# Multi-stage network: token mixers, mixture-of-experts, attention and feed-forward layers over 512 tokens

A Trainium2 kernel in raw Bass, and a series of changes to it. Each change is traced through the code, then its result is given.

The kernel carries a 512 by 1024 activation `X` through the stages in `STAGES`, with each engine's instructions issued by hand. An `Engine` object counts that engine's completions on one semaphore; `did` returns a token and `wait` makes an engine wait for it. `Banks` hands out the eight PSUM banks in rotation, and PE waits for the token in `banks.free` before it reuses one. `Weights` streams weight units into four raw buffers and splits all but those added with `split=False` into `hi` and `lo` parts for PE in six slots. In `attention`, `run` pipelines the jobs through `scores`, `turn` and `values`, with four `PB` buffers guarded by `r_p` and two `PTB` buffers guarded by `r_pt`.

## The inputs

The reference program's inputs, by name, type and shape:

~~~text
x: float32 [1, 512, 1024]
norm_mix_g: float32 [2, 1024]
norm_ffn_g: float32 [2, 1024]
norm_final_g: float32 [1024]
ab_w_in: float32 [1, 1024, 2560]
a_ln_g: float32 [1, 512]
a_ws: float32 [1, 4, 128, 128]
a_ws_b: float32 [1, 4, 128]
b_conv_w: float32 [1, 3, 512]
ab_w_out: float32 [1, 1024, 1024]
c_w_in: float32 [1, 1024, 2048]
c_conv_w: float32 [1, 4, 1024]
c_conv_b: float32 [1, 1024]
c_w_a: float32 [1, 8, 128, 128]
c_b_a: float32 [1, 1024]
c_w_x: float32 [1, 8, 128, 128]
c_b_x: float32 [1, 1024]
c_lambda: float32 [1, 1024]
c_w_out: float32 [1, 1024, 1024]
moe_w_rg: float32 [2, 1024, 4]
moe_b_rg: float32 [2, 4]
moe_w_re: float32 [2, 1024, 32]
moe_b_re: float32 [2, 32]
moe_w_gate: float32 [2, 32, 1024, 512]
moe_w_up: float32 [2, 32, 1024, 512]
moe_w_down: float32 [2, 32, 512, 1024]
ln1_g_2: float32 [2, 1024]
w_in_2: float32 [2, 1024, 2724]
fgate_b_2: float32 [2, 4]
lam_q1_2: float32 [2, 64]
lam_k1_2: float32 [2, 64]
lam_q2_2: float32 [2, 64]
lam_k2_2: float32 [2, 64]
diff_norm_g_2: float32 [2, 128]
q_norm_g_2: float32 [2, 256]
w_uq_2: float32 [2, 256, 384]
kv_norm_g_2: float32 [2, 128]
w_ukv_2: float32 [2, 128, 512]
w_o_2: float32 [2, 1024, 1024]
ln2_g_2: float32 [2, 1024]
w_up_2: float32 [2, 1024, 5632]
conv_w_2: float32 [2, 3, 5632]
conv_b_2: float32 [2, 5632]
w_down_2: float32 [2, 2816, 1024]
final_g_2: float32 [1024]
~~~

## The kernel

This version passes the check below. Parts that the changes do not touch are left out, as marked.

~~~python
import math
from contextlib import ExitStack
import numpy as np
import concourse.bass as bass
from concourse import mybir
F32 = mybir.dt.float32
F32R = mybir.dt.float32r
BF16 = mybir.dt.bfloat16
I32 = mybir.dt.int32
ALU = mybir.AluOpType
ACT = mybir.ActivationFunctionType
AX = mybir.AxisListType.X
P = 128
T = 512
NT = T // P
D = 1024
KD = D // P
NE = 32
CAP = 64
EPS = 1e-6
NEG = -1e30
UNIT = 2048
NRAW = 4
NSPLIT = 6
NOVER = T // CAP - 1
LAG = 3
BLOCKS = (3, 0, 2, 1)
PACK = [
    ("norm_mix_g", 16), ("b_conv_w", 12), ("a_ws_b", 4), ("c_conv_w", 32), ("c_conv_b", 8),
    ("c_b_a", 8), ("c_b_x", 8), ("c_lambda", 8), ("ln1_g_2", 16), ("ln2_g_2", 16), ("conv_w_2", 264),
    ("conv_b_2", 88), ("q_norm_g_2", 4), ("kv_norm_g_2", 2),
]
PCOL = {}
for _name, _n in PACK:
    PCOL[_name] = sum(n for _, n in PACK[:len(PCOL)])
NPACK = sum(n for _, n in PACK)
CONST = [
    ("ident", 128), ("tri", 128), ("trii", 128), ("ones", 128), ("mask", 512), ("dist", 512), ("fold", CAP), ("cos", 64),
    ("sin", 64), ("iota", CAP), ("iota32", 32), ("thr", NOVER), ("pri4", 4), ("pri8", 8), ("sel", 512),
]
CCOL = {}
for _name, _n in CONST:
    CCOL[_name] = sum(n for _, n in CONST[:len(CCOL)])
NCONST = sum(n for _, n in CONST)
INS = [
# ... lines 46 to 50 left out
class Engine:
    def __init__(self, nc, eng, name):
        self.e = eng
        self.sem = nc.alloc_semaphore("s_" + name)
        self.n = 0
        self.seen = {}
    def now(self):
        return (self.sem, self.n)
    def did(self, ins):
        ins.then_inc(self.sem, 1)
        self.n += 1
        return (self.sem, self.n)
    def wait(self, *tokens):
        for sem, n in tokens:
            if n > self.seen.get(id(sem), 0):
                self.seen[id(sem)] = n
                self.e.wait_ge(sem, n)
class Banks:
    def __init__(self, nc):
        self.t = [nc.alloc_psum_tensor(f"ps{i}", [P, 512], F32) for i in range(8)]
        self.free = [()] * 8
        self.i = 7
    def take(self, pe):
        self.i = (self.i + 1) % 8
        pe.wait(*self.free[self.i])
        return self.i, self.t[self.i]
class Unit:
    def __init__(self, key, parts, split, pool):
        self.key, self.parts, self.split, self.pool = key, parts, split, pool
        self.raw = self.width = self.arrived = None
        self.halves, self.slots, self.taken = [], [], ()
class Weights:
    def __init__(self, nc, SP, S, V, G):
        self.SP, self.S, self.V, self.G = SP, S, V, G
        self.raw = [nc.alloc_sbuf_tensor(f"raw{i}", [P, UNIT], F32) for i in range(NRAW)]
        self.hi = [nc.alloc_sbuf_tensor(f"whi{i}", [P, UNIT // 2], F32R) for i in range(NSPLIT)]
        self.lo = [nc.alloc_sbuf_tensor(f"wlo{i}", [P, UNIT // 2], F32R) for i in range(NSPLIT)]
        self.sem = [nc.alloc_semaphore(f"s_raw{i}") for i in range(NRAW)]
# ... lines 89 to 92 left out
        self.n_loaded = self.n_taken = self.n_filled = self.n_split = 0
    def add(self, key, parts, split=True, pool=(False, True)):
        self.plan.append(Unit(key, parts, split, pool))
    def fill(self):
        while True:
            while self.n_loaded < len(self.plan) and self.raw_free[self.n_loaded % NRAW] is not None:
                self.load(self.plan[self.n_loaded])
            if self.n_filled == len(self.plan) or self.plan[self.n_filled].raw is None:
                return
            u = self.plan[self.n_filled]
            if not u.split:
                u.halves = [(self.raw[u.raw], None, (u.arrived,))]
            elif self.split_free[self.n_split % NSPLIT] is None:
                return
            else:
                self.split(u)
            if not u.split or len(u.halves) == 2:
                self.n_filled += 1
# ... lines 111 to 121 left out
    def split(self, u):
# ... lines 123 to 127 left out
        L = self.G if u.pool[h] else self.V
        L.wait(th, u.arrived, *self.split_free[j])
        tl = L.did(L.e.tensor_tensor(lo, raw, hi.bitcast(F32), ALU.subtract))
        u.halves.append((hi, lo, (th, tl)))
        u.slots.append(j)
        u.taken += (tl,)
        self.split_free[j] = None
        if h == 1:
            self.raw_free[u.raw] = u.taken
    def take(self, key):
        self.fill()
        u = self.plan[self.n_taken]
        assert u.key == key, (u.key, key)
        self.n_taken += 1
        return u
    def done(self, u, h, token):
        if u.split:
            self.split_free[u.slots[h]] = (token,)
        else:
            self.raw_free[u.raw] = (token,)
        self.fill()
def build(nc, A, pack, const, out, cap=CAP):
    with ExitStack() as ctx:
        ctx.enter_context(nc.allow_non_contiguous_dma(reason="small rows"))
        program(nc, A, pack, const, out)
def program(nc, A, pack, const, out):
    PE = Engine(nc, nc.tensor, "pe")
    V = Engine(nc, nc.vector, "dve")
    S = Engine(nc, nc.scalar, "act")
    G = Engine(nc, nc.gpsimd, "pool")
    SP = Engine(nc, nc.sync, "sp")
    banks = Banks(nc)
    W = Weights(nc, SP, S, V, G)
    dve, act, pool, pe = nc.vector, nc.scalar, nc.gpsimd, nc.tensor
    def sb(name, shape, dt=F32):
        return nc.alloc_sbuf_tensor(name, shape, dt)
    X = sb("X", [P, NT, D])
    CT = sb("CT", [P, NCONST])
    PK = sb("PK", [P, NPACK])
    SM = sb("SM", [P, 192])
    XR = sb("XR", [P, 4, 2])
# ... lines 169 to 171 left out
    AT = sb("AT", [P, 16])
    sb_cum = sb("sb_cum", [P, 80])
    LS = sb("LS", [P, 4])
    ONE = sb("ONE", [P, 2])
# ... lines 176 to 178 left out
    def at(off, *dims, dt=F32):
        count[0] += 1
        assert base + 4 * (off + int(np.prod(dims))) <= nc.sbuf_usable_end, (off, dims)
        return nc.alloc_sbuf_tensor_at(f"w{count[0]}_{off}", [P, *dims], dt, offset=base + 4 * off)
    def f32(ap):
        return ap.bitcast(F32)
    HTH = at(0, KD, T, dt=F32R)
    HTL = at(4096, KD, T, dt=F32R)
    def cst(name):
        w = dict(CONST)[name]
        return CT[:, CCOL[name]:CCOL[name] + w]
    def col(name, i):
        return PK[:, PCOL[name] + i:PCOL[name] + i + 1]
    def cols(name, i, n):
        return PK[:, PCOL[name] + i:PCOL[name] + i + n]
    def join(*engines):
        for e in (PE, V, S, G):
            e.wait(*(o.now() for o in (PE, V, S, G)))
# ... lines 197 to 199 left out
    s_in = nc.alloc_semaphore("s_in")
    s_x = [nc.alloc_semaphore(f"s_x{c}") for c in range(NT)]
    s_c = nc.alloc_semaphore("s_c")
    for c in range(NT):
        nc.sync.dma_start(X[:, c, :], A["x"][0, P * c:P * c + P]).then_inc(s_x[c], 16)
    x_written = [(s, 16) for s in s_x]
    nc.scalar.dma_start(CT[:, :], const).then_inc(s_c, 16)
    nc.scalar.dma_start(PK[:, :], pack).then_inc(s_c, 16)
    smalls = [(fgB[:, :, :], A["fgate_b_2"].partition_broadcast(P)), (dnB[:, :, :], A["diff_norm_g_2"].partition_broadcast(P)),
              (rbB[:, :, 0:4], A["moe_b_rg"].partition_broadcast(P)),
              (rbB[:, :, 4:36], A["moe_b_re"].partition_broadcast(P))]
    for dst, src in smalls:
        nc.scalar.dma_start(dst, src).then_inc(s_in, 16)
    for e in (PE, V, G):
        e.wait((s_c, 32), (s_in, 16 * len(smalls)))
    upcoming, loaded = [], {}
    squared = [None] * NT
    def rstd(src, n, width, scratch_out, at):
        for i in range(n):
            t = S.did(act.activation(scratch_out(i), src(i), ACT.Square, accum_out=SM[:, at + i:at + i + 1]))
        return root(at, n, width, t)
    def root(at, n, width, t):
        V.wait(t)
        t = V.did(dve.tensor_scalar(SM[:, at:at + n], SM[:, at:at + n], 1.0 / width, EPS, ALU.mult, ALU.add))
# ... lines 224 to 229 left out
    def square(c, src, width, at, ready):
        S.wait(*ready, *junk_free)
        junk_free[:] = [S.did(act.activation(junk[:, 0:width], src, ACT.Square, accum_out=SM[:, at + c:at + c + 1]))]
        return junk_free[0]
    def load_sqrt():
        S.wait(*one_ready)
        one_ready[:] = [S.did(act.activation(ONE[:, 1:2], ONE[:, 0:1], ACT.Sqrt))]
    def square_x(c):
        if squared[c] is None:
            squared[c] = square(c, X[:, c, :], D, 0, [x_written[c]])
# ... lines 240 to 248 left out
    def split_out(hi, lo, bank, gain, t):
        S.wait(t)
        t = S.did(act.activation(hi, bank, ACT.Copy if gain is None else ACT.Identity,
                                 scale=1.0 if gain is None else gain))
        V.wait(t)
        if gain is None:
            return V.did(dve.tensor_tensor(lo, bank, f32(hi), ALU.subtract))
        return V.did(dve.scalar_tensor_tensor(lo, bank, gain, f32(hi), ALU.mult, ALU.subtract))
    def to_features(src, nk, dst, gain, ready, rows=P, lo=None):
        PE.wait(*ready)
        done = []
# ... lines 260 to 280 left out
    def hth(k):
        return HTH[:, k, :]
    def htl(k):
        return HTL[:, k, :]
    def norm_features(gain, xn):
        ts = norm_x(lambda c: V.did(dve.tensor_scalar(xn[:, c, :], X[:, c, :], SM[:, c:c + 1], None, ALU.mult)))
        return to_features(lambda c, k: xn[:, c, P * k:P * k + P], KD, hth, gain, ts, lo=htl)
    def plan_cols(key, w, c0, n, order=(0, 1)):
        for j, u in enumerate(order):
            W.add((key, j), [(4, n, w[512 * u:512 * u + 512, c0:c0 + n].rearrange("(k p) n -> p k n", p=P))])
    def dense(key, ks, outs, width, a, evac, ready, feature=False, between=None):
        bs = [banks.take(PE) for _ in outs]
        steps = [(ui, nk // 2, h) for ui, nk in enumerate(ks) for h in range(2)]
# ... lines 294 to 324 left out
    HALF = (4, 4)
    ALL4 = (0, 1, 2, 3)
    H = (hth, htl)
    def scopy(dst, src, t, func=ACT.Copy, **kw):
        S.wait(t)
        return S.did(act.activation(dst, src, func, **kw))
    def plan_out(key, w, order=(0, 1)):
        for n in range(2):
            plan_cols((key, n), w, 512 * n, 512, order)
    def add_to_x(n, last=False):
        def evac(c, bank, t):
            V.wait(t)
            x = X[:, c, 512 * n:512 * n + 512]
            t = x_written[c] = V.did(dve.tensor_tensor(x, bank[:, :], x, ALU.add))
            if last:
                square_x(c)
            return t
        return evac
    def last_product(*tokens):
        S.wait(*tokens)
        for f in upcoming:
            f()
        load_sqrt()
    def project_out(key, a, ready, between=None):
        used = (V.now(), PE.now())
        for n in range(2):
            if n:
                last_product(*used)
            dense((key, n), HALF, ALL4, 512, a, add_to_x(n, n == 1), ready, between=None if n else between)
    def log_sigmoid(dst, src, z, s, q, ready):
        V.wait(*ready)
        t = V.did(dve.tensor_scalar(z, src, -1.0, None, ALU.mult))
# ... lines 357 to 382 left out
    def plan_ab():
        for s in (2, 3, 4, 1, 0):
            plan_cols(("ab", s), A["ab_w_in"][0], 512 * s, 512)
        plan_out("abo", A["ab_w_out"][0], order=(1, 0))
    def mixer_ab():
        U = at(8192, 4, 512)
        VV = at(10240, 4, 512)
        GB = at(12288, 4, 512)
        GC = at(14336, 4, 512)
        CV = at(16384, 4, 512)
        YA = at(18432, 4, 512)
        WS = at(20480, 4, 128)
        WT = at(20992, 4, 128)
        lnB = at(21504, 512)[:, :]
        XN = at(12288, 4, 1024)
        s_ws = nc.alloc_semaphore("s_ws")
        nc.scalar.dma_start(WS[:, :, :], A["a_ws"][0].rearrange("h t s -> t h s")).then_inc(s_ws, 16)
        nc.scalar.dma_start(lnB, A["a_ln_g"][0].partition_broadcast(P)).then_inc(s_ws, 16)
        hready = norm_features(lambda k: col("norm_mix_g", k), XN)
        G.wait((s_ws, 32))
# ... lines 403 to 408 left out
        def ev2(m, bank, t):
            V.wait(t, tg)
            return V.did(dve.tensor_tensor(GC[:, m, :], bank[:, :], GC[:, m, :], ALU.mult))
        dense(("ab", 4), HALF, ALL4, 512, H, ev2, hready, True)
        V.wait(V.now())
        YCH = at(12288, 4, 512, dt=F32R)
        YCL = at(14336, 4, 512, dt=F32R)
# ... lines 416 to 436 left out
        def ev(c, bank, t):
            S.wait(t)
            t = S.did(act.activation(VV[:, c, :], bank[:, :], ACT.Gelu_apprx_tanh, accum_out=SM[:, 8 + c:9 + c]))
            tv.append(t)
            return t
        dense(("ab", 1), HALF, ALL4, 512, H, ev, hready)
# ... lines 443 to 446 left out
        for c in range(NT):
            tc.append(V.did(dve.tensor_scalar(VV[:, c, :], VV[:, c, :], SM[:, 8 + c:9 + c], None, ALU.subtract)))
        for c in range(NT):
            t = square(c, VV[:, c, :], 512, 12, [tc[c]])
        root(12, NT, 512, t)
        V.wait((s_ws, 32))
        for c in range(NT):
            vdone = V.did(dve.scalar_tensor_tensor(VV[:, c, :], VV[:, c, :], SM[:, 12 + c:13 + c], lnB,
                                                   ALU.mult, ALU.mult))
        uready = []
        def ev_u(c, bank, t):
            uready.append(scopy(U[:, c, :], bank[:, :], t, ACT.Gelu_apprx_tanh))
            return uready[-1]
        dense(("ab", 0), HALF, ALL4, 512, H, ev_u, hready)
        PE.wait(tw, vdone)
        V.wait(*uready)
        for h in range(4):
            b, bank = banks.take(PE)
            t = PE.did(pe.matmul(bank[:, :].rearrange("p (a b) -> p a b", a=4), WT[:, h, :], VV[:, :, P * h:P * h + P],
                                 start=True, stop=True))
            V.wait(t)
            ty = V.did(dve.scalar_tensor_tensor(YA[:, :, P * h:P * h + P], bank[:, :].rearrange("p (a b) -> p a b", a=4),
                                                col("a_ws_b", h), U[:, :, P * h:P * h + P], ALU.add, ALU.mult))
            banks.free[b] = (ty,)
        def transposes(ui):
            if ui == 1:
                yconv.extend(to_features(lambda c, k: YA[:, c, P * k:P * k + P], 4, hth, None, [ty], lo=htl))
# ... lines 474 to 483 left out
    def mixer_rglru():
        XC = at(8192, 8, 512)
        RB = at(12288, 8, 512)
        IB = at(16384, 8, 512)
        XT = at(20480, 4, 512)
        GT = [at(22528, 4, 512), XT]
        AA = at(8192, 8, 512)
        YH = at(8192, 8, 512, dt=F32R)
        YL = at(16384, 8, 512, dt=F32R)
# ... lines 493 to 517 left out
        def gelu_part(s):
            def ev(o, bank, t):
                S.wait(*((q_read[4 + o],) if s else ()))
                return scopy(GT[s][:, o, :], bank[:, :], t, ACT.Gelu_apprx_tanh)
            dense(("gt", s), HALF, ALL4, 512, H, ev, hready, True)
            return S.now()
# ... lines 524 to 578 left out
        def rows(w, u):
            return [(4, 512, w[512 * u:512 * u + 512].rearrange("(k p) n -> p k n", p=P))]
# ... lines 581 to 590 left out
    def load_moe(layer):
        gB = at(20480, 1024)
        WR = at(21504, KD, 36)
        s_wr = nc.alloc_semaphore(f"s_wr{layer}")
        nc.scalar.dma_start(gB[:, :], A["norm_ffn_g"][layer].partition_broadcast(P)).then_inc(s_wr, 16)
        nc.scalar.dma_start(WR[:, :, 0:4], A["moe_w_rg"][layer].rearrange("(k p) n -> p k n", p=P)).then_inc(s_wr, 16)
        nc.scalar.dma_start(WR[:, :, 4:36], A["moe_w_re"][layer].rearrange("(k p) n -> p k n", p=P)).then_inc(s_wr, 16)
        loaded["moe", layer] = gB, WR, s_wr
    def moe(layer):
        HB = [at(2048 * j, 4, 1024, dt=BF16) for j in range(3)]
        HF = at(8192, 4, 1024)
        HTF = at(12288, KD, T)
# ... lines 603 to 606 left out
        CB = at(7168, 3, P, dt=BF16)
# ... lines 608 to 621 left out
        L = at(R0, 4, 36)[:, :, :]
        GE = at(R0 + 144, 4, 4)[:, :, :]
        G1 = at(R0 + 160, 4, 4)[:, :, :]
        TM = at(R0 + 176, 4, 32)[:, :, :]
        ES = at(R0 + 304, 4, 8)[:, :, :]
# ... lines 627 to 630 left out
        MASK = at(R0 + 464, 4, 32, dt=BF16)[:, :, :]
        CNT = at(7360, 32)[:, :]
        CMP = at(7392, 32, NOVER)[:, :, :]
        K0 = 6720
        SID = at(K0, 4, 32)[:, :, :]
        GATE = at(K0 + 128, 4, 32)[:, :, :]
        OE = at(K0 + 256, 32)[:, :]
        OS = at(K0 + 288, 32)[:, :]
        ON = at(K0 + 320, 32)[:, :]
        OH = at(K0 + 352, 32)[:, :]
        scs = at(K0 + 384, 16, 4)
        sc = [scs[:, i, :] for i in range(16)]
        BC = scs[:, 12, 0:1]
        GP = [scs[:, 13, 0:2], scs[:, 14, 0:2]]
        GC_ = [scs[:, 13, 2:3], scs[:, 14, 2:3]]
        EI = XR[:, 2 * layer, 0:1].bitcast(I32)
        NI = XR[:, 2 * layer + 1, 0:1].bitcast(I32)
        PE.wait((s_wr, 48), *hready)
        b, bank = banks.take(PE)
        for c in range(NT):
            for k in range(KD):
# ... lines 652 to 654 left out
        def v(ins):
            t = V.did(ins)
            V.wait(t)
            return t
        def bc(a, shape, axis):
            return a.unsqueeze(axis).to_broadcast(shape)
        V.wait(t)
        t = v(dve.tensor_tensor(L, bank[:, 0:144].rearrange("p (a b) -> p a b", a=4),
                                bc(rbB[:, layer, :], [P, 4, 36], 1), ALU.add))
        banks.free[b] = (t,)
        gl, el = L[:, :, 0:4], L[:, :, 4:36]
        gm, gs, gp, vm, m1, m2, ed, p1, p2 = sc[:9]
        def first_max(dst, src, m, pri, n, tmp):
            v(dve.tensor_reduce(m, src, AX, ALU.max))
            v(dve.tensor_tensor(tmp, src, bc(m, [P, 4, n], 2), ALU.is_equal))
            v(dve.tensor_tensor(tmp, tmp, bc(pri, [P, 4, n], 1), ALU.mult))
            v(dve.tensor_reduce(vm, tmp, AX, ALU.max))
            return v(dve.tensor_tensor(dst, tmp, bc(vm, [P, 4, n], 2), ALU.is_equal))
# ... lines 673 to 679 left out
        def by_group(a):
            return a.rearrange("p c (g e) -> p c g e", g=4)
# ... lines 682 to 713 left out
        def blocks():
            t = v(dve.tensor_copy(CNT, counts[1][:, 128:160]))
            v(dve.tensor_tensor(CMP, bc(CNT, [P, 32, NOVER], 2), bc(cst("thr"), [P, 32, NOVER], 1), ALU.is_gt))
            v(dve.tensor_reduce(ON, CMP, AX, ALU.add))
            v(dve.tensor_tensor_scan(OE, cst("ones")[:, 0:32], ON, 0.0, ALU.mult, ALU.add))
            v(dve.tensor_tensor(OS, OE, ON, ALU.subtract))
            v(dve.tensor_copy(NI, OE[:, 31:32]))
            return t, v(dve.memset(BC, 0.0))
        SEL = [at(16384, 4, P, dt=BF16), at(16640, 4, P, dt=BF16)]
        ST = [at(17408, 512, dt=F32R), at(17920, 512, dt=F32R)]
        XG = [at(8192, 2, 8, P, dt=F32R), at(10240, 2, 8, P, dt=F32R)]
        YH = [at(12288, 1024, dt=F32R), at(14336, 1024, dt=F32R)]
        YL = [at(13312, 1024, dt=F32R), at(15360, 1024, dt=F32R)]
        TG = [at(18432, 512), at(18944, 512)]
        TU = [at(19456, 512), at(19968, 512)]
        HS = [at(20480, 4, 64), at(20736, 4, 64)]
        HD = [at(20992, 4, 64), at(21248, 4, 64)]
        HDT = [at(21504, 4, 128, dt=F32R), at(22016, 4, 128, dt=F32R)]
        YT = [at(22528, 512), at(23040, 512)]
        YF = at(23552, 1024)
# ... lines 734 to 741 left out
        def one_hot(p):
            u = p % 2
            V.wait(*r_sel[u])
            return V.did(dve.tensor_tensor(SEL[u][:, :, :].rearrange("p c (e s) -> p c e s", e=2),
                                           cst("iota").unsqueeze(1).unsqueeze(1).to_broadcast([P, 4, 2, CAP]),
                                           SID[:, :, 2 * p:2 * p + 2].unsqueeze(3).to_broadcast([P, 4, 2, CAP]),
                                           ALU.is_equal))
        def gather(p, j, ready):
# ... lines 750 to 767 left out
            for e in range(2):
                tl = V.did(dve.tensor_tensor(dst[:, e, :, CAP:P], src[:, e, :, :], f32(dst[:, e, :, 0:CAP]),
                                             ALU.subtract))
            banks.free[b] = (tl,)
            return [th, tl]
        def slots(p, ready):
# ... lines 774 to 781 left out
                              start=(c == 0), stop=(c == NT - 1))
            t = PE.did(i)
            r_sel[u] = (t,)
            S.wait(t, *r_st[u])
            ts = S.did(act.activation(ST[u][:, :], bb[:, 0:512], ACT.Copy))
            V.wait(ts, *r_gp[u])
            V.did(dve.tensor_reduce(GC_[u][0:64, :], bank[0:64, 256:259], AX, ALU.add))
            t = V.did(dve.tensor_reduce(GC_[u][64:128, :], bank[64:128, 259:262], AX, ALU.add))
            banks.free[b] = (t,)
            return ts, t
        def expand(kind, e, between):
            b, bank = banks.take(PE)
            xg = XG[e // 2 % 2]
            for s_ in range(4):
                if s_ % 2 == 0:
                    unit = W.take((kind, layer, e, s_ // 2))
                hi, lo, there = unit.halves[s_ % 2]
                PE.wait(*there)
                hi, lo = (w.rearrange("p (k n) -> p k n", k=2) for w in (hi, lo))
                for k in range(2):
                    x = xg[:, e % 2, 2 * s_ + k, :]
                    pe.matmul(bank[:, :], x, hi[:, k, :], start=(s_ == 0 and k == 0), stop=False)
                    ins = pe.matmul(bank[:, :], x, lo[:, k, :], start=False, stop=(s_ == 3 and k == 1))
                t = PE.did(ins)
                W.done(unit, s_ % 2, t)
                if s_ == 1:
                    between()
            return b, bank, t
        def evacuate(dst, b, bank, t, free):
            S.wait(t, *free)
            t = S.did(act.activation(dst[:, :], bank[:, :], ACT.Copy))
            banks.free[b] = (t,)
            return t
# ... lines 815 to 835 left out
        def contract(e, ready, between):
# ... lines 837 to 854 left out
            for n in range(2):
                b, bank = bs[n]
                S.wait(t, *r_yt[n])
                ta = S.did(act.activation(YT[n][0:64, :], bank[64:128, :], ACT.Copy))
                V.wait(ta, *r_yf[0])
                ty = V.did(dve.tensor_tensor(YF[64 * h:64 * h + 64, 512 * n:512 * n + 512], bank[0:64, :],
                                             YT[n][0:64, :], ALU.add))
                r_yt[n] = banks.free[b] = (ty,)
                out_.append(ty)
            return out_
        def weigh(p, ready, tgate):
            u = p % 2
            S.wait(tgate, *ready, *r_y[u])
            ta = S.did(act.activation(YH[u][:, :], YF[:, :], ACT.Identity, scale=GC_[u]))
            V.wait(ta)
            t = V.did(dve.scalar_tensor_tensor(YL[u][:, :], YF[:, :], GC_[u], f32(YH[u][:, :]), ALU.mult, ALU.subtract))
            r_yf[0] = (t,)
            r_gp[u] = (t,)
            return t
        def combine(t_, ready, c):
            PE.wait(*ready)
            for n in range(2):
                b, bank = banks.take(PE)
                for u in range(2):
                    s_ = ST[u][:, P * c:P * c + P]
                    pe.matmul(bank[:, :], s_, YH[u][:, 512 * n:512 * n + 512], start=(u == 0), stop=False)
                    i = pe.matmul(bank[:, :], s_, YL[u][:, 512 * n:512 * n + 512], start=False, stop=(u == 1))
                t = PE.did(i)
                banks.free[b] = (add_to_x(n, t_ == NE // 4 - 1 and n == 1)(c, bank, t),)
            if c == NT - 1:
                for u in range(2):
# ... lines 886 to 949 left out
        SELO = at(16384, 4, P, dt=BF16)
        SGO = at(16896, 4, P)
        STO = at(17408, 512)
        XGO = at(8192, 8, 64)
        WO = at(10240, 4096)
        YO = at(14336, 1024)
        HG = at(18432, 512)
        HDO = at(18944, 512)
        HDTO = at(20480, 4, 64)
        TM = at(21504, 4, 32)[:, :, :]
        wg, wu, wd = A["moe_w_gate"][layer], A["moe_w_up"][layer], A["moe_w_down"][layer]
        with nc.If(nblocks > 0):
            s_w, s_l = s_loop_w, s_loop
            nc.sync.wait_ge(*PE.now())
            with nc.Fori(0, nblocks):
                n = [0]
                def step(eng, ins):
                    ins.then_inc(s_l, 1)
                    n[0] += 1
                    return n[0]
                def after(eng):
                    eng.wait_ge(s_l, n[0])
                def vs(ins):
                    step(dve, ins)
                    after(dve)
                vs(dve.tensor_scalar(OH, OS, BC, None, ALU.is_le))
                vs(dve.tensor_scalar(ON, OE, BC, None, ALU.is_gt))
                vs(dve.tensor_tensor(OH, OH, ON, ALU.mult))
                vs(dve.tensor_tensor(ON, OH, cst("iota32"), ALU.mult))
                vs(dve.tensor_reduce(sc[9][:, 0:1], ON, AX, ALU.add))
                vs(dve.tensor_copy(EI, sc[9][:, 0:1]))
                after(nc.sync)
                e = nc.sync.value_load(EI[0:1, 0:1], min_val=0, max_val=NE - 1)
                loads = [0]
                def fetch(wsrc, kk):
                    after(nc.sync)
                    src = wsrc[bass.ds(e, 1)].rearrange("e (k p) n -> p (e k) n", p=P)
                    nc.sync.dma_start(WO[:, :].rearrange("p (k n) -> p k n", k=kk), src).then_inc(s_w, 16)
                    loads[0] += 16
                fetch(wg, KD)
                vs(dve.tensor_tensor(ON, OH, OS, ALU.mult))
                vs(dve.tensor_reduce(sc[9][:, 1:2], ON, AX, ALU.add))
                vs(dve.tensor_tensor(sc[9][:, 2:3], sc[9][:, 1:2], BC, ALU.subtract))
                vs(dve.tensor_scalar(sc[9][:, 2:3], sc[9][:, 2:3], float(CAP), float(-CAP), ALU.mult, ALU.add))
                for src, dst, off in ((SID, sc[10], sc[9][:, 2:3]), (GATE, sc[11], None)):
                    vs(dve.tensor_tensor(TM, src, bc(OH, [P, 4, 32], 1), ALU.mult))
                    vs(dve.tensor_reduce(dst, TM, AX, ALU.add))
                    if off is not None:
                        vs(dve.tensor_scalar(dst, dst, off, None, ALU.add))
                for c in range(NT):
                    vs(dve.tensor_scalar(SELO[:, c, 0:CAP], cst("iota"), sc[10][:, c:c + 1], None, ALU.is_equal))
                    vs(dve.tensor_scalar(SGO[:, c, 0:CAP], SELO[:, c, 0:CAP], sc[11][:, c:c + 1], None, ALU.mult))
                after(pe)
                for kk in range(KD):
                    for c in range(NT):
                        for q, part in enumerate(HB):
                            i = pe.matmul(banks.t[0][:, CAP * kk:CAP * kk + CAP], part[:, c, P * kk:P * kk + P],
                                          SELO[:, c, 0:CAP], start=(c == 0 and q == 0), stop=(c == NT - 1 and q == 2))
                for c in range(NT):
                    i = pe.transpose(banks.t[1][0:CAP, P * c:P * c + P], SGO[:, c, 0:CAP], ident)
                step(pe, i)
                after(dve)
# ... lines 1012 to 1036 left out
                for m in range(2):
                    for k in range(4):
                        i = pe.matmul(banks.t[5 + m][0:CAP, :], HDTO[:, k, :], w[:, k, 512 * m:512 * m + 512],
                                      start=(k == 0), stop=(k == 3))
                step(pe, i)
                after(dve)
                for m in range(2):
                    vs(dve.tensor_copy(YO[0:CAP, 512 * m:512 * m + 512], banks.t[5 + m][0:CAP, :]))
                for c in range(NT):
                    after(pe)
                    for m in range(2):
                        i = pe.matmul(banks.t[2 * (c % 2) + m][:, :], STO[0:CAP, P * c:P * c + P],
                                      YO[0:CAP, 512 * m:512 * m + 512], start=True, stop=True)
                    step(pe, i)
                    after(dve)
                    for m in range(2):
                        x = X[:, c, 512 * m:512 * m + 512]
                        vs(dve.tensor_tensor(x, banks.t[2 * (c % 2) + m][:, :], x, ALU.add))
                vs(dve.tensor_scalar(BC, BC, 1.0, None, ALU.add))
                nc.all_engine_barrier(sems_to_clear=range(s_loop.num, s_loop.num + 2))
        join()
    s_loop = nc.alloc_semaphore("s_loop")
    s_loop_w = nc.alloc_semaphore("s_loop_w")
    def plan_att(i):
        w = A["w_in_2"][i]
        plan_cols(("mla", i), w, 2308, 416)
        plan_cols(("dq", i), w, 772, 512)
        W.add(("up", i), [(2, 384, A["w_uq_2"][i].rearrange("(k p) n -> p k n", p=P)),
                          (1, 512, A["w_ukv_2"][i].rearrange("(k p) n -> p k n", p=P))], split=False)
        for key, c0, n in (("dk", 1284, 512), ("dv", 1796, 512), ("fv", 512, 260), ("fqk", 0, 512)):
            plan_cols((key, i), w, c0, n)
        plan_out(("atto", i), A["w_o_2"][i])
    def load_att(i):
        LQ = at(24192, 4, 64)
        s_lq = nc.alloc_semaphore(f"s_lq{i}")
        for j, nm in enumerate(("lam_q1_2", "lam_k1_2", "lam_q2_2", "lam_k2_2")):
            nc.scalar.dma_start(LQ[:, j, :], A[nm][i].partition_broadcast(P)).then_inc(s_lq, 16)
        loaded["att", i] = LQ, s_lq
    def attention(i):
        O = at(8192, 4, 1024)
        XN = at(8192, 4, 1024)
        PBT = at(12288, LAG + 1, 512)
        PB = [PBT[:, j, :] for j in range(LAG + 1)]
        PTT = at(14336, 2, 512)
        PTB = [PTT[:, j, :] for j in range(2)]
        BT = at(15360, 2, 512)
        VM = O[:, :, 0:256]
        Q1 = O[:, :, 256:640]
        K1 = O[:, :, 640:1024].rearrange("p c (h n) -> p c h n", h=4)
        CTT = at(12288, 3, 512)
        KR = at(14336, 4, 32)
        QT = at(16384, 4, 512)
        KT = at(18432, 4, 512)
        DQ = at(20480, 4, 512)
        CM = at(22528, 4, 384)
        DK = at(22528, 4, 512)
        DV = at(16384, 4, 512)
        O1B = at(18432, 4, 128)
        SQ = at(18944, 16, 128, dt=BF16)
        FQK = at(20480, 4, 512)
        FV = at(22528, 4, 260)
        NB = at(23568, 512)[:, :]
        CROW = at(24080, 512)
        LQ, s_lq = loaded.pop(("att", i))
        LM = at(24448, 2, 64)
        tr = at(24576, 2, 16)
        hready = norm_features(lambda k: col("ln1_g_2", 8 * i + k), XN)
        def cm_evac(c, bank, t):
            scopy(CM[:, c, :], bank[:, 0:384], t)
            return scopy(KR[:, c, :], bank[:, 384:416], t)
# ... lines 1107 to 1161 left out
        for h in range(4):
            t = V.did(dve.tensor_copy(K1[:, :, h, 64:96], KR[:, :, :]))
        S.wait(nlam)
        dense(("dk", i), HALF, ALL4, 512, H, lambda m, bank, t: scopy(DK[:, m, :], bank[:, :], t), hready, True)
        to_features(lambda c, h: Q1[:, c, 96 * h:96 * h + 96], 4, lambda h: QT[0:96, h, :], None, [t], rows=96)
# ... lines 1167 to 1170 left out
        turns = [0]
        def scores(m, job):
            qc, q, k, vals, dv, scale, bias, finish = job
            n = P * (qc + 1)
            mx, sm = AT[:, m % 8:m % 8 + 1], AT[:, 8 + m % 8:9 + m % 8]
            if callable(bias):
                bias = bias()
            b, bank = banks.take(PE)
            t = PE.did(pe.matmul(bank[:, 0:n], q, k[:, 0:n], start=True, stop=True))
            u = m % (LAG + 1)
            V.wait(t, *r_p[u])
            t = V.did(dve.scalar_tensor_tensor(PB[u][:, 0:n], bank[:, 0:n], scale, bias, ALU.mult, ALU.add))
            banks.free[b] = (t,)
            V.wait(t)
            t = V.did(dve.tensor_reduce(mx, PB[u][:, 0:n], AX, ALU.max, negate=True))
            S.wait(t)
            t = S.did(act.activation(PB[u][:, 0:n], PB[u][:, 0:n], ACT.Exp, bias=mx, accum_out=sm))
            return m, job, t
        def turn(m, job, t):
            qc = job[0]
            n = P * (qc + 1)
            u, w_ = m % (LAG + 1), m % 2
            PE.wait(t)
            b, bank = banks.take(PE)
            for j in range(qc + 1):
                ins = pe.transpose(bank[:, P * j:P * j + P], PB[u][:, P * j:P * j + P], ident)
            tp = PE.did(ins)
            r_p[u] = (tp,)
            S.wait(tp, *r_pt[w_])
            tc = S.did(act.activation(PTB[w_][:, 0:n], bank[:, 0:n], ACT.Copy))
            banks.free[b] = (tc,)
            sm = AT[:, 8 + m % 8:9 + m % 8]
            V.wait(t)
            tr_ = V.did(dve.reciprocal(sm, sm))
            return m, job, tc, tr_
        def values(m, job, tc, tr_):
            qc, q, k, vals, dv, scale, bias, finish = job
            w_ = m % 2
            PE.wait(tc)
            b, bank = banks.take(PE)
            for j in range(qc + 1):
                ins = pe.matmul(bank[:, 0:dv], PTB[w_][:, P * j:P * j + P], vals(j), start=(j == 0), stop=(j == qc))
            t = PE.did(ins)
            r_pt[w_] = (t,)
            V.wait(tr_, t)
            banks.free[b] = (finish(bank, AT[:, 8 + m % 8:9 + m % 8]),)
        def to_o(dst):
            def finish(bank, sm):
                return V.did(dve.tensor_scalar(dst, bank[:, 0:64], sm, None, ALU.mult))
            return finish
        def run(jobs, meanwhile=None):
            nj, m0 = len(jobs), turns[0]
            first, second = [], []
            for m in range(nj + LAG + 1):
                if m < nj:
                    first.append(scores(m0 + m, jobs[m]))
                if m == LAG - 1 and meanwhile:
                    meanwhile()
                if LAG <= m < nj + LAG:
                    second.append(turn(*first[m - LAG]))
                if m > LAG:
                    values(*second[m - LAG - 1])
            turns[0] += nj
        mask = cst("mask")
        PE.wait(S.now(), V.now())
        V.wait(PE.now())
        S.wait(PE.now())
        jobs = []
        for h in range(4):
            for qc in BLOCKS:
                jobs.append((qc, QT[0:96, h, P * qc:P * qc + P], KT[0:96, h, :],
                             lambda j, h=h: VM[:, j, 64 * h:64 * h + 64], 64, 96 ** -0.5,
                             mask[:, 512 - P * (qc + 1):512], to_o(O[:, qc, 768 + 64 * h:832 + 64 * h])))
        run(jobs)
        S.wait(PE.now())
        V.wait(PE.now())
        jobs = []
        slopes = [2.0 ** (-2.0 * (h + 1)) for h in range(4)]
        for h in range(4):
            for qc in BLOCKS:
                u = (NT * h + qc) % 4
                def alibi(h=h, fresh=(qc == BLOCKS[0])):
                    w_ = h % 2
                    if fresh:
                        V.wait(V.now())
                        t = V.did(dve.scalar_tensor_tensor(BT[:, w_, :], cst("dist"), -slopes[h], mask, ALU.mult, ALU.add))
                        V.wait(t)
                bias = BT[:, h % 2, 512 - P * (qc + 1):512]
                vals = lambda j, h=h: DV[:, j, P * h:P * h + P]
                o = O[:, qc, 256 + P * h:384 + P * h]
                def f1(bank, sm, u=u):
                    return V.did(dve.tensor_scalar(O1B[:, u, :], bank[:, 0:128], sm, None, ALU.mult))
                def f2(bank, sm, u=u, o=o):
                    V.wait(nlam)
                    t = V.did(dve.tensor_tensor(sm, sm, LS[:, 3:4], ALU.mult))
                    V.wait(t)
                    return V.did(dve.scalar_tensor_tensor(o, bank[:, 0:128], sm, O1B[:, u, :], ALU.mult, ALU.add))
                b1 = (lambda bias=bias, alibi=alibi: (alibi(), bias)[1])
                jobs.append((qc, DQ[0:64, h, P * qc:P * qc + P], DK[0:64, h, :], vals, 128, 0.125, b1, f1))
                jobs.append((qc, DQ[64:128, h, P * qc:P * qc + P], DK[64:128, h, :], vals, 128, 0.125, bias, f2))
        def values_of_diff():
            dense(("dv", i), HALF, ALL4, 512, H, lambda c, bank, t: scopy(DV[:, c, :], bank[:, :], t), hready)
            PE.wait(S.now())
        run(jobs, values_of_diff)
        S.wait(V.now())
        for c in range(NT):
# ... lines 1277 to 1296 left out
        LF = sb_cum[:, 0:16].rearrange("p (c h) -> p c h", c=4)
        CU = sb_cum[:, 16:32].rearrange("p (c h) -> p c h", c=4)
# ... lines 1299 to 1315 left out
        def features_of_o(ks):
            for k, t in zip(ks, to_features(lambda c, j: O[:, c, P * ks[j]:P * ks[j] + P], len(ks),
                                            lambda j: HTH[:, ks[j], :], None, [diff_done, V.now()],
                                            lo=lambda j: HTL[:, ks[j], :])):
                oready[k] = t
# ... lines 1321 to 1361 left out
    FFN_PARTS = ((0, (4, 4, 4)), (12, (4, 4, 2)))
# ... lines 1363 to 1376 left out
    def ffn(i):
        AH = at(8192, 12, 512, dt=F32R)
        AL = at(14336, 12, 512, dt=F32R)
        GG = at(20480, 4, 512)
        UU = at(22528, 4, 512)
        XN = at(8192, 4, 1024)
# ... lines 1383 to 1395 left out
        for m0, groups in FFN_PARTS:
            m = m0
            aready = []
            for n in groups:
                def ev_g(o, bank, t, m=m):
                    t = conv(GG[:, o, :], bank, m + o, t, r_g[o])
                    S.wait(t)
                    r_g[o] = (S.did(act.activation(GG[:, o, :], GG[:, o, :], ACT.Silu)),)
                    return t
                def ev_u(o, bank, t, m=m, m0=m0, r_a=r_a, aready=aready):
                    y = UU[:, o, :]
                    t = tb = conv(y, bank, 22 + m + o, t, r_g[o])
                    V.wait(t, *r_g[o])
                    t = V.did(dve.tensor_tensor(y, y, GG[:, o, :], ALU.mult))
                    S.wait(*r_a)
                    t = split_out(AH[:, m + o - m0, :], AL[:, m + o - m0, :], y, None, t)
                    r_g[o] = (t,)
                    aready.append(t)
                    return tb
# ... lines 1415 to 1425 left out
    def load_final(g):
        gB = at(22528, 1024)[:, :]
        s_g = nc.alloc_semaphore("s_g" + g)
        nc.scalar.dma_start(gB, A[g].partition_broadcast(P)).then_inc(s_g, 16)
        loaded[g] = gB, s_g
    def final_norm(g, dst):
        gB, s_g = loaded.pop(g)
        V.wait((s_g, 16))
        def apply(c):
            x_written[c] = V.did(dve.scalar_tensor_tensor(dst[:, c, :], X[:, c, :], SM[:, c:c + 1], gB,
                                                          ALU.mult, ALU.mult))
        norm_x(apply)
# ... lines 1438 to 1469 left out
    s_out = nc.alloc_semaphore("s_out")
# ... lines 1471 to 1474 left out
WORK = (
    {0: [("gather", 2, 0)], 2: [("gather", 2, 1)]},
    {2: [("combine", -5, 0)], 3: [("combine", -5, 1)], 4: [("combine", -5, 2)], 5: [("combine", -5, 3), ("slots", -1, 0), ("slots", 1, 0), ("pick", 3, 0)]},
    {0: [("gather", 2, 0)], 2: [("gather", 2, 1)]},
    {2: [("pick", 3, 0)]},
)
POOL_G = ((False, True), (False, True))
POOL_U = ((False, True), (False, True))
POOL_D = ((False, True), (False, True))
STAGES = (("ab", 0), ("moe", 0), ("lru", 0), ("moe", 1), ("fn", 0), ("att", 0), ("ffn", 0), ("att", 1), ("ffn", 1),
          ("out", 0))
def constants():
    c = np.zeros((P, NCONST), np.float32)
    def put(name, a):
        c[:a.shape[0], CCOL[name]:CCOL[name] + dict(CONST)[name]] = a
# ... lines 1490 to 1503 left out
    put("iota", np.tile(np.arange(CAP, dtype=np.float32), (P, 1)))
    put("iota32", np.tile(np.arange(32, dtype=np.float32), (P, 1)))
    put("thr", np.tile(CAP * np.arange(1, NOVER + 1, dtype=np.float32), (P, 1)))
    put("pri4", np.tile(4 - np.arange(4, dtype=np.float32), (P, 1)))
    put("pri8", np.tile(8 - np.arange(8, dtype=np.float32), (P, 1)))
# ... lines 1509 to 1513 left out
def kernel(**inputs):
# ... lines 1515 to 1518 left out
    for name in INS:
        a = np.ascontiguousarray(inputs[name])
        arrays["in_" + name] = a
        aps[name] = nc.dram_tensor("in_" + name, a.shape, F32, kind="ExternalInput").ap()
    pack = np.concatenate([np.ascontiguousarray(inputs[n]).reshape(w, P).T for n, w in PACK], axis=1)
    for name, a in (("pack", np.ascontiguousarray(pack)), ("const", constants())):
        arrays["in_" + name] = a
        aps[name] = nc.dram_tensor("in_" + name, a.shape, F32, kind="ExternalInput").ap()
    out = nc.dram_tensor("out", (1, T, D), F32, kind="ExternalOutput").ap()
# ... lines 1528 to 1531 left out
~~~

## The check

Each version is built for the chip and then run in the instruction-level simulator with its race detector on. The run must end, and the outputs must be finite and agree with the reference within bounds. A version can fail by a data race (a PSUM bank conflict among them), a semaphore race, a deadlock, NaN or inf, wrong values, a read of memory that it has not written, or a refusal by the build. The simulator fills memory that was never written with NaN and refuses most reads of bytes that still belong to an earlier tile.

## Change 1, to the kernel above

~~~diff
--- before.py
+++ after.py
@@ -205,15 +205,18 @@
     x_written = [(s, 16) for s in s_x]
     nc.scalar.dma_start(CT[:, :], const).then_inc(s_c, 16)
     nc.scalar.dma_start(PK[:, :], pack).then_inc(s_c, 16)
-    smalls = [(fgB[:, :, :], A["fgate_b_2"].partition_broadcast(P)), (dnB[:, :, :], A["diff_norm_g_2"].partition_broadcast(P)),
-              (rbB[:, :, 0:4], A["moe_b_rg"].partition_broadcast(P)),
-              (rbB[:, :, 4:36], A["moe_b_re"].partition_broadcast(P))]
-    for dst, src in smalls:
-        nc.scalar.dma_start(dst, src).then_inc(s_in, 16)
     for e in (PE, V, G):
-        e.wait((s_c, 32), (s_in, 16 * len(smalls)))
+        e.wait((s_c, 32))
     upcoming, loaded = [], {}
     squared = [None] * NT
+    def load_smalls():
+        smalls = [(fgB[:, :, :], A["fgate_b_2"].partition_broadcast(P)),
+                  (dnB[:, :, :], A["diff_norm_g_2"].partition_broadcast(P)),
+                  (rbB[:, :, 0:4], A["moe_b_rg"].partition_broadcast(P)),
+                  (rbB[:, :, 4:36], A["moe_b_re"].partition_broadcast(P))]
+        for dst, src in smalls:
+            nc.scalar.dma_start(dst, src).then_inc(s_in, 16)
+        V.wait((s_in, 16 * len(smalls)))
     def rstd(src, n, width, scratch_out, at):
         for i in range(n):
             t = S.did(act.activation(scratch_out(i), src(i), ACT.Square, accum_out=SM[:, at + i:at + i + 1]))
@@ -453,6 +456,7 @@
         for c in range(NT):
             vdone = V.did(dve.scalar_tensor_tensor(VV[:, c, :], VV[:, c, :], SM[:, 12 + c:13 + c], lnB,
                                                    ALU.mult, ALU.mult))
+        load_smalls()
         uready = []
         def ev_u(c, bank, t):
             uready.append(scopy(U[:, c, :], bank[:, :], t, ACT.Gelu_apprx_tanh))
@@ -1055,6 +1059,7 @@
                 vs(dve.tensor_scalar(BC, BC, 1.0, None, ALU.add))
                 nc.all_engine_barrier(sems_to_clear=range(s_loop.num, s_loop.num + 2))
         join()
+        load_sqrt()
     s_loop = nc.alloc_semaphore("s_loop")
     s_loop_w = nc.alloc_semaphore("s_loop_w")
     def plan_att(i):
@@ -1213,6 +1218,7 @@
             t = PE.did(ins)
             r_pt[w_] = (t,)
             V.wait(tr_, t)
+            S.wait(tr_, t)
             banks.free[b] = (finish(bank, AT[:, 8 + m % 8:9 + m % 8]),)
         def to_o(dst):
             def finish(bank, sm):
@@ -1259,9 +1265,9 @@
                 vals = lambda j, h=h: DV[:, j, P * h:P * h + P]
                 o = O[:, qc, 256 + P * h:384 + P * h]
                 def f1(bank, sm, u=u):
-                    return V.did(dve.tensor_scalar(O1B[:, u, :], bank[:, 0:128], sm, None, ALU.mult))
+                    return S.did(act.activation(O1B[:, u, :], bank[:, 0:128], ACT.Identity, scale=sm))
                 def f2(bank, sm, u=u, o=o):
-                    V.wait(nlam)
+                    V.wait(S.now())
                     t = V.did(dve.tensor_tensor(sm, sm, LS[:, 3:4], ALU.mult))
                     V.wait(t)
                     return V.did(dve.scalar_tensor_tensor(o, bank[:, 0:128], sm, O1B[:, u, :], ALU.mult, ALU.add))
~~~

The change defers the four small loads to `load_smalls()` inside `mixer_ab`, adds `load_sqrt()` after `join()` in `moe`, and moves `f1` to the scalar engine with matching waits. Two things are to be checked: whether every reader of `fgB`, `dnB` and `rbB` is ordered after `s_in` reaches its full count, and whether `f1` and `f2` are ordered on `bank`, `sm`, `O1B` and `LS`.

`load_smalls` issues four loads, each with `.then_inc(s_in, 16)`, and `V.wait((s_in, 16 * len(smalls)))` asks for all 64 increments. The printed reader, `bc(rbB[:, layer, :], [P, 4, 36], 1)` in `moe`, is a vector instruction issued after that wait, since `("ab", 0)` precedes `("moe", 0)`. PE, V, S and G past `moe`'s `join()` have each waited on `V.now()`, so later stages lie behind the loads too. `load_sqrt()` first waits on `one_ready`.

In `values`, `S.wait(tr_, t)` precedes `finish`: `t` is the PE product in `bank`, `tr_` the reciprocal in `sm`. `banks.free[b]` then holds the scalar token of `f1`, for which PE's next use of the bank waits.

`f2` is the next job. Its `V.wait(S.now())` covers the `O1B` write, and `LS` as well, because the scalar queue passed `S.wait(nlam)` before the `DK` copies. `O1B[:, u, :]` is rewritten eight jobs later: `f1` of job m waits for a `tr_` issued at step m + 3, behind `f2` of job m - 7 at step m - 3 on the in-order vector queue.

Verdict: it passes the check.

Result: the version passed the check.

## Change 2, on top of change 1

~~~diff
--- before.py
+++ after.py
@@ -24,7 +24,7 @@
 NSPLIT = 6
 NOVER = T // CAP - 1
 LAG = 3
-BLOCKS = (3, 0, 2, 1)
+BLOCKS = (3, 1, 2, 0)
 PACK = [
     ("norm_mix_g", 16), ("b_conv_w", 12), ("a_ws_b", 4), ("c_conv_w", 32), ("c_conv_b", 8),
     ("c_b_a", 8), ("c_b_x", 8), ("c_lambda", 8), ("ln1_g_2", 16), ("ln2_g_2", 16), ("conv_w_2", 264),
@@ -1059,7 +1059,6 @@
                 vs(dve.tensor_scalar(BC, BC, 1.0, None, ALU.add))
                 nc.all_engine_barrier(sems_to_clear=range(s_loop.num, s_loop.num + 2))
         join()
-        load_sqrt()
     s_loop = nc.alloc_semaphore("s_loop")
     s_loop_w = nc.alloc_semaphore("s_loop_w")
     def plan_att(i):
@@ -1218,7 +1217,6 @@
             t = PE.did(ins)
             r_pt[w_] = (t,)
             V.wait(tr_, t)
-            S.wait(tr_, t)
             banks.free[b] = (finish(bank, AT[:, 8 + m % 8:9 + m % 8]),)
         def to_o(dst):
             def finish(bank, sm):
@@ -1228,12 +1226,12 @@
             nj, m0 = len(jobs), turns[0]
             first, second = [], []
             for m in range(nj + LAG + 1):
-                if m < nj:
-                    first.append(scores(m0 + m, jobs[m]))
-                if m == LAG - 1 and meanwhile:
+                if m == LAG and meanwhile:
                     meanwhile()
                 if LAG <= m < nj + LAG:
                     second.append(turn(*first[m - LAG]))
+                if m < nj:
+                    first.append(scores(m0 + m, jobs[m]))
                 if m > LAG:
                     values(*second[m - LAG - 1])
             turns[0] += nj
@@ -1265,9 +1263,9 @@
                 vals = lambda j, h=h: DV[:, j, P * h:P * h + P]
                 o = O[:, qc, 256 + P * h:384 + P * h]
                 def f1(bank, sm, u=u):
-                    return S.did(act.activation(O1B[:, u, :], bank[:, 0:128], ACT.Identity, scale=sm))
+                    return V.did(dve.tensor_scalar(O1B[:, u, :], bank[:, 0:128], sm, None, ALU.mult))
                 def f2(bank, sm, u=u, o=o):
-                    V.wait(S.now())
+                    V.wait(nlam)
                     t = V.did(dve.tensor_tensor(sm, sm, LS[:, 3:4], ALU.mult))
                     V.wait(t)
                     return V.did(dve.scalar_tensor_tensor(o, bank[:, 0:128], sm, O1B[:, u, :], ALU.mult, ALU.add))
~~~

The change returns `f1` and `f2` to their vector-engine forms, drops `load_sqrt()` after `join()` and a scalar wait, reorders `BLOCKS`, and issues `scores` after `turn` in `run`. Two things are to be checked: whether `first[m - LAG]` and `r_p` are set before `turn` and `scores` use them, and whether `DV`, written in `meanwhile`, is ordered against its readers and earlier users of its bytes.

At step m, `turn(*first[m - LAG])` now precedes the append of job m. `first` then holds jobs 0 to m - 1, so index m - 3 exists from m = 3 on and names the right job. Job m writes `PB[m % 4]`. The previous user, job m - 4, had its `turn` at step m - 1, which set `r_p[u]` to its transposes; these follow the `Exp`, which follows the reduce. `PTB` holds likewise: `turn` of job j runs at step j + 3, and `values` of job j - 2 set `r_pt` at step j + 2.

`DV` and `QT` are both `at(16384, 4, 512)`. PE reads `QT` in the first `run`, and `S.wait(PE.now())` follows that `run` before the scalar copies write `DV`. `meanwhile` runs at step 3 and ends with `PE.wait(S.now())`; the first `values` comes at step 4.

`f1` and `f2` are vector instructions behind `V.wait(tr_, t)`. The inner `V.wait(t)` of `f2` counts past the `O1B` write of `f1`, and `nlam` covers `LS`.

Verdict: it passes the check.

Result: the version passed the check.

## Change 3, on top of change 2

~~~diff
--- before.py
+++ after.py
@@ -456,7 +456,6 @@
         for c in range(NT):
             vdone = V.did(dve.scalar_tensor_tensor(VV[:, c, :], VV[:, c, :], SM[:, 12 + c:13 + c], lnB,
                                                    ALU.mult, ALU.mult))
-        load_smalls()
         uready = []
         def ev_u(c, bank, t):
             uready.append(scopy(U[:, c, :], bank[:, :], t, ACT.Gelu_apprx_tanh))
@@ -1059,6 +1058,7 @@
                 vs(dve.tensor_scalar(BC, BC, 1.0, None, ALU.add))
                 nc.all_engine_barrier(sems_to_clear=range(s_loop.num, s_loop.num + 2))
         join()
+        load_sqrt()
     s_loop = nc.alloc_semaphore("s_loop")
     s_loop_w = nc.alloc_semaphore("s_loop_w")
     def plan_att(i):
~~~

The change removes the call of `load_smalls()` from `mixer_ab` and adds a call of `load_sqrt()` after `join()` in `moe`. Two things are to be checked: whether `load_sqrt` orders its accesses of `ONE` through `one_ready`, and whether `fgB`, `dnB` and `rbB` are written, and their `s_in` increments waited for, before their first reads.

`load_sqrt` opens with `S.wait(*one_ready)` and then stores the token of its own activation in that list. Each call therefore waits for the previous write of `ONE[:, 1:2]`, and the added call after `join()` is one more link in that chain. This place holds.

The four `dma_start` calls that fill `fgB`, `dnB` and `rbB` stand in the body of `load_smalls`, together with `V.wait((s_in, 16 * len(smalls)))`. In the version it starts from, the one call of that function is the line in `mixer_ab` that the diff deletes. The `def` remains, but no load is issued, and `s_in` receives none of its 64 increments. The wait has gone with the loads, so no engine blocks.

After `("ab", 0)` comes `("moe", 0)`. There the vector engine adds `bc(rbB[:, layer, :], [P, 4, 36], 1)` to the router product in `bank`. All 36 of those columns were never written, so this is a read of unwritten memory. `fgB` and `dnB` lack their loads through the same deletion.

Verdict: it reads memory that it has not written, or goes out of bounds.

Result: the version read memory that it had not written, or went out of bounds.

~~~text
RuntimeError: Attempt to read data for sbuf tensor rbB (id: 27) accessed memory that's uninitialized
~~~

## Change 4, to the kernel above

~~~diff
--- before.py
+++ after.py
@@ -1259,9 +1259,9 @@
                 vals = lambda j, h=h: DV[:, j, P * h:P * h + P]
                 o = O[:, qc, 256 + P * h:384 + P * h]
                 def f1(bank, sm, u=u):
-                    return V.did(dve.tensor_scalar(O1B[:, u, :], bank[:, 0:128], sm, None, ALU.mult))
+                    return S.did(act.activation(O1B[:, u, :], bank[:, 0:128], ACT.Identity, scale=sm))
                 def f2(bank, sm, u=u, o=o):
-                    V.wait(nlam)
+                    V.wait(S.now())
                     t = V.did(dve.tensor_tensor(sm, sm, LS[:, 3:4], ALU.mult))
                     V.wait(t)
                     return V.did(dve.scalar_tensor_tensor(o, bank[:, 0:128], sm, O1B[:, u, :], ALU.mult, ALU.add))
~~~

The change moves the scaling in `f1` from the vector engine to a scalar-engine activation, and makes `f2` wait for `S.now()` in place of `nlam`. Two things are to be checked: whether the scalar engine's read of `bank` and `sm` in `f1` is ordered after `t` and `tr_`, and whether `f2` is ordered after the writes of `LS` and `O1B`.

In `values`, PE writes `bank` and returns `t`, and the line before `finish` is `V.wait(tr_, t)`. Only the vector queue waits there. `f1` now reads `bank` with `act.activation`, and no `S.wait` stands in `f1` or in `values`.

Take job 0, whose `values` runs at step 4. The scalar queue's latest wait on PE is `S.wait(tp, *r_pt[w_])` in `turn` of job 1, earlier in that step, and `tp` precedes the matmuls of `values` on PE. The scalar engine may therefore read the bank while PE is still writing it. The PSUM page of the Trainium skill says that such a pair on one bank and quadrant is not arbitrated and raises a collision. `sm` is covered for this job, because `scores` of job 4 made the scalar queue wait for a vector reduce issued after `tr_`.

`f2` holds: `V.wait(S.now())` includes the `O1B` write, and the scalar queue passed `S.wait(nlam)` before its `DK` copies, so `LS` is covered. The unordered read of `bank` is a data race.

Verdict: it fails with a data race.

Result: the version failed with a data race.

~~~text
PsumBankConflict: PSUM bank conflict (core 0): Activation READ(ps3) and the earlier PE WRITE(ps3) both use PSUM bank 3, partitions 0-31, and nothing orders them: the earlier instruction is PE instruction #9517 and engine Activation is only synchronized with PE instructions through #9513. Two engines may not access one 2048-byte PSUM bank within the same 32-partition quadrant at the same time, reads included and whether or not their bytes overlap (here partitions 0-127 on PE and 0-127 on Activation): the bank is one single-ported RAM per partition and the hardware does not arbitrate. On trn2 the NEFF runs to completion and NRT reports TRAINIUM_NC_ERROR_TYPE_PSUM_COLLISION (NRT_EXEC_COMPLETED_WITH_ERR, code 1004), a colliding read can return corrupted data and a colliding Activation or DVE write is mostly dropped; measured for every pairing of a PE write, an Activation read or write and a DVE read or write in one block, clean across quadrants and across banks. Order the two with a semaphore wait, or put them on different banks. (neuron-cc's scheduler fences such pairs, in a pass concourse does not run; Tile serializes the accesses to each PSUM bank.)
[cut]
~~~

## Change 5, on top of change 2

~~~diff
--- before.py
+++ after.py
@@ -24,7 +24,7 @@
 NSPLIT = 6
 NOVER = T // CAP - 1
 LAG = 3
-BLOCKS = (3, 1, 2, 0)
+BLOCKS = (3, 0, 2, 1)
 PACK = [
     ("norm_mix_g", 16), ("b_conv_w", 12), ("a_ws_b", 4), ("c_conv_w", 32), ("c_conv_b", 8),
     ("c_b_a", 8), ("c_b_x", 8), ("c_lambda", 8), ("ln1_g_2", 16), ("ln2_g_2", 16), ("conv_w_2", 264),
@@ -1059,6 +1059,7 @@
                 vs(dve.tensor_scalar(BC, BC, 1.0, None, ALU.add))
                 nc.all_engine_barrier(sems_to_clear=range(s_loop.num, s_loop.num + 2))
         join()
+        load_sqrt()
     s_loop = nc.alloc_semaphore("s_loop")
     s_loop_w = nc.alloc_semaphore("s_loop_w")
     def plan_att(i):
~~~

The change sets `BLOCKS` to `(3, 0, 2, 1)` and adds a call of `load_sqrt()` after `join()` in `moe`. Two things are to be checked: whether `load_sqrt` orders its accesses of `ONE` through `one_ready` at the new place, and whether `alibi` writes `BT` for each head before any block in the new order reads it.

`load_sqrt` reads `ONE[:, 0:1]` and writes `ONE[:, 1:2]` after `S.wait(*one_ready)`, then replaces the list with its own token. `last_product` already calls it in `project_out`. The call after `join()` waits for the token left by the call before it, and the next call waits for this one, so the writes of `ONE[:, 1:2]` form a chain on the scalar engine.

`fresh=(qc == BLOCKS[0])` is true for qc = 3, which still comes first. Each head has eight jobs, `f1` and `f2` for each of four blocks. Job 8h carries `b1`, which calls `alibi` inside `scores` before the bias is used. `alibi` writes all 512 columns of `BT[:, h % 2, :]` and then does `V.wait(t)`. The blocks 0, 2 and 1 that follow read the last 128, 384 and 256 of those columns.

Head h overwrites the half of head h - 2. In this `run`, all reads of `BT` are vector instructions in `scores`, which runs in job order, and `V.wait(V.now())` in `alibi` waits for them before the write.

Verdict: it passes the check.

Result: the version passed the check.
